# A change to a kernel

A Trainium2 kernel in raw Bass. Each change is traced through the code before it is run; then its result is given, and at the end why.

## The inputs

From the reference program:

~~~python
D_MODEL = 1024
BATCH = 1
SEQ = 256
DEPTH = 2
N_A_LAYERS = DEPTH // 2
N_B_LAYERS = DEPTH - N_A_LAYERS
RMS_EPS = 1e-6
RWKV_HEAD = 64
RWKV_HEADS = D_MODEL // RWKV_HEAD
LORA_DECAY = 64
LORA_AAA = 64
LORA_MV = 32
LORA_GATE = 160
LNX_EPS = 64e-5
ATT_HEAD = 64
HEADS_PER_GROUP = D_MODEL // ATT_HEAD
DILATED_GROUPS = ((128, 1), (512, 4), (2048, 16))
N_GROUPS = len(DILATED_GROUPS)
BLOCK = 128
ROPE_THETA = 10000.0
Q_WIDTH = N_GROUPS * HEADS_PER_GROUP * ATT_HEAD
O_WIDTH = HEADS_PER_GROUP * ATT_HEAD
D_FF = -(-8 * D_MODEL // (3 * 256)) * 256
kernel_name = "yoco_rwkv7_dilated_window_hybrid"
_drawn_inputs = setup_inputs
def setup_inputs(seed: int = 0) -> dict:
    key = jax.random.key(seed)
    ks = iter(jax.random.split(key, 64))
    D, NA, NB = D_MODEL, N_A_LAYERS, N_B_LAYERS
    nrm = lambda shape, scale: jax.random.normal(next(ks), shape, jnp.float32) * scale
    gain = lambda shape: 1.0 + nrm(shape, 0.02)
    return {
        "x": nrm((BATCH, SEQ, D), 1.0),
        "a_norm_g": gain((NA, D)),
        "a_mu": jax.random.uniform(next(ks), (NA, 6, D), jnp.float32),
        "a_w_r": nrm((NA, D, D), D ** -0.5),
        "a_w_k": nrm((NA, D, D), D ** -0.5),
        "a_w_v": nrm((NA, D, D), D ** -0.5),
        "a_w0": jax.random.uniform(next(ks), (NA, D), jnp.float32, -6.5, -1.5),
        "a_w1": nrm((NA, D, LORA_DECAY), D ** -0.5),
        "a_w2": nrm((NA, LORA_DECAY, D), 0.1 * LORA_DECAY ** -0.5),
        "a_a0": nrm((NA, D), 0.1),
        "a_a1": nrm((NA, D, LORA_AAA), D ** -0.5),
        "a_a2": nrm((NA, LORA_AAA, D), 0.5 * LORA_AAA ** -0.5),
        "a_v0": nrm((NA - 1, D), 0.1),
        "a_v1": nrm((NA - 1, D, LORA_MV), D ** -0.5),
        "a_v2": nrm((NA - 1, LORA_MV, D), 0.5 * LORA_MV ** -0.5),
        "a_g1": nrm((NA, D, LORA_GATE), D ** -0.5),
        "a_g2": nrm((NA, LORA_GATE, D), LORA_GATE ** -0.5),
        "a_k_k": 0.85 + nrm((NA, D), 0.05),
        "a_k_a": 1.0 + nrm((NA, D), 0.05),
        "a_r_k": -0.04 + nrm((NA, RWKV_HEADS, RWKV_HEAD), 0.02),
        "a_lnx_g": gain((NA, D)),
        "a_lnx_b": nrm((NA, D), 0.01),
        "a_w_o": nrm((NA, D, D), D ** -0.5),
        "kv_norm_g": gain((D,)),
        "w_kv": nrm((D, 2 * Q_WIDTH), D ** -0.5),
        "k_norm_g": gain((N_GROUPS, ATT_HEAD)),
        "b_norm_g": gain((NB, D)),
        "b_w_q": nrm((NB, D, Q_WIDTH), D ** -0.5),
        "b_q_norm_g": gain((NB, N_GROUPS, ATT_HEAD)),
        "b_w_o": nrm((NB, O_WIDTH, D), O_WIDTH ** -0.5),
        "f_norm_g": gain((DEPTH, D)),
        "f_w_gu": nrm((DEPTH, D, 2 * D_FF), D ** -0.5),
        "f_w_down": nrm((DEPTH, D_FF, D), D_FF ** -0.5),
    }
def setup_inputs(seed=0):
    import zlib
    import numpy as np
    out = dict(_drawn_inputs(seed))
    spreads = {}
    factors = {'a_w1': 8.0,
     'a_w2': 8.0,
     'a_lnx_g': 5.291,
     'a_lnx_b': 8.0,
     'kv_norm_g': 8.0,
     'k_norm_g': 8.0,
     'b_norm_g': 8.0,
     'b_q_norm_g': 8.0,
     'f_norm_g': 2.877}
    for name, (base, spread) in spreads.items():
        noise = np.random.default_rng([zlib.crc32(name.encode()), seed]).standard_normal(out[name].shape)
        drawn = base * np.exp(spread * noise) if base else spread * noise
        out[name] = __import__('jax').numpy.asarray(drawn.astype(out[name].dtype))
    for name, factor in factors.items():
        out[name] = (out[name] * factor).astype(out[name].dtype)
    return out
~~~

## The kernel

This version passes the check below. Parts that the changes do not touch are left out, as marked.

~~~python
import math
import numpy as np
import concourse.bass as bass
from concourse import mybir
from contextlib import ExitStack
F32 = mybir.dt.float32
I32 = mybir.dt.int32
F32R = mybir.dt.float32r
ALU = mybir.AluOpType
ACT = mybir.ActivationFunctionType
AX = mybir.AxisListType
P = 128
D, T = 1024, 256
KT, RT = D // P, T // P
# ... lines 15 to 26 left out
ROWS = ["mu0", "mu1", "mu2", "mu3", "mu4", "mu5", "w0", "a0", "k_k", "k_a", "r_k", "lnx_g", "lnx_b", "norm_g"]
NR = len(ROWS)
# ... lines 29 to 70 left out
def program(nc, ins, out):
    ctx = ExitStack()
    with ctx:
        def sb(name, shape, dt=F32):
            return ctx.enter_context(nc.sbuf_tensor(name, shape, dt))
        def sem(name):
            return ctx.enter_context(nc.semaphore(name))
# ... lines 78 to 87 left out
        par = sb("par", [P, KT, NR])
# ... lines 89 to 104 left out
        pl = sb("pl", [P, 2, 2])
# ... lines 106 to 108 left out
        raws.enter_context(nc.sbuf_tensor("under_x_lo", [P, 2 * KT * T], F32))
# ... lines 110 to 114 left out
        y_hi, y_lo = (first.enter_context(nc.sbuf_tensor(n, [P, 2, T], F32R)) for n in ("y_hi", "y_lo"))
# ... lines 116 to 127 left out
        bank = [ctx.enter_context(nc.psum_tensor(f"bank{i}", [P, 512], F32)) for i in range(3)]
# ... lines 129 to 133 left out
        bank = [b[:, :] for b in bank]
        names = {}
        def S(name):
            if name not in names:
                names[name] = sem(name)
            return names[name]
# ... lines 140 to 181 left out
        gT = cg.take(512)
        bv = nrm
# ... lines 184 to 192 left out
        yT = cg.take(512, "p (n t) -> p n t", n=2)
        scratch0 = work[:, WORK - D:WORK]
        tri = C("tri").bitcast(I32).rearrange("p (m t) -> p m t", m=4)
        levels = C("levels").rearrange("p (l b t) -> p l b t", l=LEVELS - 3, b=2)
        BLK = (slice(0, HD), slice(HD, P))
        QUARTERS = [slice(b * QB, (b + 1) * QB) for b in range(P // QB)]
        PAIRS = ((QUARTERS[0], QUARTERS[1]), (QUARTERS[2], QUARTERS[3]))
        corners = [v.rearrange("p (u t) -> p u t", u=4) for v in (flat_k, kkr.rearrange("p n t -> p (n t)"))]
        NGRP = D // 256
        xr_hi, xk_hi = (x_hi[:, i, :].rearrange("p (k t) -> p k t", k=KT) for i in range(2))
        xr_lo, xk_lo, xv_lo = (x_lo[:, i, :].rearrange("p (k t) -> p k t", k=KT) for i in range(3))
        xv_hi = xv_hi_[:, :].rearrange("p (k t) -> p k t", k=KT)
        vw_hi = vw_hi_[:, :]
# ... lines 206 to 212 stand in the diff
        second = ExitStack()
        def sb2(name, shape, dt=F32):
            return second.enter_context(nc.sbuf_tensor(name, shape, dt))
        wsp = sb2("wsp", [P, 2, 2, 3072], F32R)
        hsp = sb2("hsp", [P, 2, KT * T], F32R)
        asp = sb2("asp", [P, 2, 2, T], F32R)
        fhn = sb2("fhn", [P, RT, D])
        sg = sb2("sg", [P, 2, T])
        am = sb2("am", [P, T])
        squared = sb2("squared", [P, D])
        PASSES = ((0, 0), (0, 1), (1, 0))
        side = rows[:, 0:512].rearrange("p (m t) -> p m t", m=2)
# ... lines 225 to 232 left out
        def sbv(name, shape):
            h = sb(name, shape)
            return h[tuple(slice(0, n) for n in shape)]
# ... lines 236 to 263 left out
        OUT_BANKS = (0, 1, 3, 2)
# ... lines 265 to 306 left out
        def _(sp):
# ... lines 308 to 333 left out
            for it in range(1, NGRP):
# ... lines 335 to 346 left out
            sp.wait_ge(S("pe_wo"), NGRP * 4 - 4)
            load_out(NGRP - 1)
# ... lines 349 to 368 left out
            sp.wait_ge(S("pe_r"), NGRP)
# ... lines 370 to 406 left out
            for i in range(4):
                r, cols_ = i // 2, slice(i % 2 * 512, (i % 2 + 1) * 512)
# ... lines 409 to 412 left out
        def _(pe):
# ... lines 414 to 495 left out
            def turn_output(it, chunks=range(2), b=2):
                pe.wait_ge(S("dve_on"), it * 2 + (chunks[-1] - 1))
                for n in range(2):
                    for c in chunks:
                        m = pe.transpose(bank[b][:, (2 * n + c) * P:(2 * n + c + 1) * P], on[:, c, n, :], ident)
                m.then_inc(S("pe_on"), 1)
            def product_o(it, tiles=range(RT), done=0, halves_=range(2)):
                if it < NGRP:
                    pe.wait_ge(S("dve_mix_lo"), it * 6)
                    pe.wait_ge(S("dve_y_lo"), it)
                else:
                    pe.wait_ge(S("dve_y"), it + done)
                    if tiles[0] == 0:
# ... lines 509 to 516 stand in the diff
                            if it == NGRP:
                                w = wmix[:, 3, :].rearrange("p (n d) -> p n d", n=2)[:, n, cut]
                                m = mm(o, yT[:, n, r * P:(r + 1) * P], w, n == 0, n == 1)
                                continue
                            w_parts = [v.rearrange("p (n d) -> p n d", n=2)[:, n, cut] for v in (ow_hi, mix_lo[:, 3, :])]
                            for c, a in PASSES:
                                m = mm(o, (y_hi, y_lo)[c][:, n, r * P:(r + 1) * P], w_parts[a], n == 0 and a + c == 0, n == 1 and c == 1)
                        m.then_inc(S("pe_wo"), 1)
            def second_rank(it):
                pe.wait_ge(s_l2, it * 64 + 64)
                for n in range(2):
                    mw = mm(bank[0][:, n * T:(n + 1) * T], wa2[0:LW, n * P:(n + 1) * P], twa[0:LW, :])
                    ma = mm(bank[1][:, n * T:(n + 1) * T], wa2[LW:P, n * P:(n + 1) * P], twa[LW:P, :])
                mw.then_inc(S("pe_z"), 1)
                ma.then_inc(S("pe_z"), 1)
            def group(it, behind=True, ahead=True):
                def next_keys(v):
# ... lines 534 to 540 stand in the diff
                def sums_of_squares():
                    pe.wait_ge(S("act_sq"), it + 1)
                    for i in range(4):
                        m = mm(bank[3][:, 2 * i:2 * i + 2], sq[:, i // 2, i % 2 * P:(i % 2 + 1) * P], halves[:, 0:P:HD])
                    m.then_inc(S("pe_ss"), 1)
                def turn_norms():
                    pe.wait_ge(S("act_rn"), it + 1)
                    for i in range(4):
                        m = pe.transpose(bank[3][:, i * P:(i + 1) * P], rn[:, i * P:(i + 1) * P], ident)
                    m.then_inc(S("pe_rn"), 1)
                if behind:
                    second_rank(it)
                if behind:
                    pe.wait_ge(S("dve_x_lo"), 4)
                    pe.wait_ge(S("dve_mix_lo"), it * 6 - 2)
# ... lines 556 to 565 left out
                    turn_norms()
                    project(4, 0, xr, "pe_r", (2, 3))
                if not behind:
                    pe.wait_ge(s_wm[2], 16)
                    pe.wait_ge(S("dve_mix"), 2)
                def values(quarters):
                    if behind:
                        project_parts(6, 2, vw_hi, (xv_hi, xv_lo), "pe_v", quarters)
                    else:
                        project(6, 2, xv, "pe_v", quarters)
                early = EARLY
                if behind:
                    pe.wait_ge(S("dve_v_lo"), it * 2 + 2)
# ... lines 579 to 592 stand in the diff
                        if c == 1:
                            pe.wait_ge(S("act_mats"), it * 8 + read)
                        for nn in range(2):
                            for h in range(2):
                                hp = slice(h * HD, (h + 1) * HD)
                                m = mm(bank[banks[h]][:, nn * 256:(nn + 1) * 256], src[hp, nn, c * P:(c + 1) * P],
                                       ar[hp, nn, c, :, :].rearrange("p m t -> p (m t)"))
                                if nn == 1:
# ... lines 601 to 609 stand in the diff
                        m.then_inc(S("pe_tk"), 1)
                    elif l in (2, 3):
                        n = l - 2
                        pe.wait_ge(S("act_lora"), 5)
                        if n == 0:
                            pe.wait_ge(S("dve_rkr"), it + 1)
                            if behind:
                                pe.wait_ge(S("dve_xadd"), it * 4)
                            mm(bank[7], halves, rkr.rearrange("p n t -> p (n t)")).then_inc(S("pe_bonus"), 1)
                        mm(bank[5][:, n * T:(n + 1) * T], g2s[:, 0, n * P:(n + 1) * P], tg[:, 0, :], True, False)
                        m = mm(bank[5][:, n * T:(n + 1) * T], g2s[:, 1, n * P:(n + 1) * P], tg[:, 1, :], False, True)
                        if n == 1:
                            m.then_inc(S("pe_g"), 1)
# ... lines 623 to 626 left out
                                m = pe.transpose(bank[6][:, (2 * c + n) * P:(2 * c + n + 1) * P],
                                                 vT[:, n * T + c * P:n * T + (c + 1) * P], ident)
                        m.then_inc(S("pe_tv"), 1)
                    elif l == 5:
                        pe.wait_ge(S("act_vn"), it * 2 + 1)
                        pe.wait_ge(S("pool_M"), it * 2 + 1)
                        for u in range(4):
                            m = mm(bank[6][:, u * HD:(u + 1) * HD], M[:, u, 2, :], Vn[:, 0, u // 2, (u % 2) * HD:(u % 2 + 1) * HD])
                        m.then_inc(S("pe_z0"), 1)
                def quarter(b, u):
                    return b[:, u % 4 * QB:(u % 4 + 1) * QB]
                for l in range(1, LEVELS - 1):
                    corner = l == LEVELS - 2
# ... lines 640 to 646 stand in the diff
                                m = mm(quarter(bank[q], u)[o, :], w, Tq[i, u, :])
                        m.then_inc(S("pe_X"), 1)
                        if l == 1 and q == 0:
                            values_fill(0)
                    if l == 1:
                        pe.wait_ge(S("dve_mats"), it * 4 + 4)
                        pe.wait_ge(S("act_mats"), it * 8 + 8)
                    for q in range(2):
                        pe.wait_ge(S("dve_X"), it * 12 + 2 * l + q - 1)
                        for u in range(4 * q, 4 * q + 4):
                            for o, i in PAIRS if corner else zip(BLK, BLK):
                                m = mm(quarter(bank[2 + q], u)[o, :], (Xq if corner else Xc)[i, u, :], Uc[i, u, :])
                        m.then_inc(S("pe_U"), 1)
# ... lines 660 to 693 left out
                for u in range(4):
                    hh = slice((u % 2) * HD, (u % 2 + 1) * HD)
# ... lines 696 to 713 left out
                if not ahead:
                    turn_output(NGRP, [0])
                pe.wait_ge(S("act_uu"), it * 2 + 2)
                for n in range(2):
                    mm(bank[6][:, n * P:(n + 1) * P], ar[:, n, 1, 1, :], St[:, n, :], True, False)
                    for h in range(2):
                        u = 2 * n + h
                        hh = slice(h * HD, (h + 1) * HD)
# ... lines 722 to 734 left out
            group(0, behind=False)
            for it in range(1, NGRP):
                group(it, ahead=it < NGRP - 1)
            product_o(NGRP, [0])
            keep_clock(1, 4)
            turn_output(NGRP, [1], 3)
            keep_clock(6, 4)
            product_o(NGRP, [1], 1, [0])
            turn_half_rows(0, 0)
            product_o(NGRP, [1], 1, [1])
            def ffn(layer):
                base = layer * NF
                def high_rows(f, b, r):
                    cut = slice(r * P, (r + 1) * P)
                    pe.wait_ge(S("dve_hsp"), 4 * layer + 2 * r + 2)
                    pe.wait_ge(S("act_gu_hi"), f + (base + 1))
                    for m_ in range(2):
                        o = gu_bank(b, m_).rearrange("p (s t) -> p s t", s=2)[:, :, cut]
                        for k in range(KT):
                            mm(o, gus[b][:, 0, k, m_, :], hparts[:, :, k, cut], r == 0 and k == 0, False)
                def low_weights(b, m_, cut=slice(0, T)):
                    for k in range(KT):
                        m = mm(gu_bank(b, m_)[:, cut], gus[b][:, 1, k, m_, :], hparts[:, 0, k, cut], False, k == KT - 1 and cut.stop == T)
                    if cut.stop == T:
# ... lines 759 to 783 left out
                if layer > 0:
                    turn_half_rows(2 * RT, 1)
                    pe.wait_ge(S("dve_gu_lo"), base + 1)
                    for m_ in range(2):
                        low_weights(0, m_, slice(0, P))
                for f in range(2):
                    high_rows(f, f, 1)
                    pe.wait_ge(S("dve_gu_lo"), f + (base + 1))
                    for m_ in range(2):
                        low_weights(f, m_, slice(P if layer > 0 and f == 0 else 0, T))
# ... lines 794 to 834 left out
            def product_out(r, j, ks):
                for k in ks:
                    piece, high = wo_at(j, k)
                    pe.wait_ge(S("dve_wo_lo"), piece + 1)
                    o, cut = bank[OUT_BANKS[2 * r + j]], slice(r * P, (r + 1) * P)
                    mm(o, oT[:, k, cut], high, k == 0, False)
                    mm(o, oT_lo[:, k, cut], high, False, False)
                    m = mm(o, oT[:, k, cut], wmix_low[:, k, j * 512:(j + 1) * 512], False, k == KT - 1)
                if KT - 1 in ks:
                    m.then_inc(S("pe_awo"), 1)
            def heads(p, b):
# ... lines 846 to 884 left out
                def scores():
# ... lines 886 to 891 left out
                    for r in range(RT):
                        for g in range(1, NG):
                            for e in range(2):
                                same = slice(r * P + e * HD, r * P + (e + 1) * HD)
# ... lines 896 to 953 left out
        def _(act):
# ... lines 955 to 965 left out
            def half_squares(stage, r, halves_=range(2)):
                for j in halves_:
                    i = 2 * r + j
                    if stage == 0:
                        act.wait_ge(S("dve_xadd"), 4 * NGRP - 4 + i + 1)
# ... lines 971 to 978 left out
                    cols = slice(j * 512, (j + 1) * 512)
# ... lines 980 to 988 left out
            for r in range(RT):
                act.wait_ge(S("pe_turned"), 2 * r + 2)
                for q in range(4):
                    m = A(hT[:, 4 + q, r * P:(r + 1) * P], bank[2 * r + 1][:, q * P:(q + 1) * P], ACT.Copy, scale=par[:, 4 + q, NR - 1:NR])
                m.then_inc(S("act_turned"), 1)
            act.wait_ge(s_lora, 32)
            for k in range(KT):
                m = A(a1m[:, k, :], a1s[:, k, :], ACT.Copy, scale=par[:, k, 4:5])
# ... lines 997 to 999 left out
            for s_ in range(4):
                part = slice(32 * s_, 32 * s_ + 32)
# ... lines 1002 to 1013 left out
            def group(it, behind=True, ahead=True):
                if behind:
# ... lines 1016 to 1025 left out
                if not behind:
# ... lines 1027 to 1037 left out
                def decays():
                    act.wait_ge(S("dve_G"), it + 1)
                    A(En.rearrange("p (q t) -> p q t", q=4), Gc[:, :, 1:129], ACT.Exp, scale=KAPPA).then_inc(S("act_E"), 1)
                    if behind:
# ... lines 1042 to 1050 left out
                if behind:
# ... lines 1052 to 1054 left out
                if behind:
                    act.wait_ge(S("dve_y"), it)
                    if it > 1:
                        act.wait_ge(S("pe_wo"), it * 4 - 4)
                    A(y_hi[:, :, :], yT[:, :, :], ACT.Copy).then_inc(S("act_y_hi"), 1)
                if not behind:
                    decays()
                if not behind:
# ... lines 1063 to 1070 left out
                if ahead:
                    act.wait_ge(s_wm[1], it * 16 + 32)
                    A(kw_hi, wmix[:, 1, :], ACT.Copy).then_inc(S("act_mix_hi"), 1)
                if not behind:
# ... lines 1075 to 1077 left out
                if not ahead:
# ... lines 1079 to 1083 left out
                if ahead:
                    act.wait_ge(s_wm[0], it * 16 + 32)
                    A(rw_hi, wmix[:, 0, :], ACT.Copy).then_inc(S("act_mix_hi"), 1)
                if ahead:
# ... lines 1088 to 1091 left out
                if not ahead:
# ... lines 1093 to 1097 left out
                if behind:
                    act.wait_ge(S("dve_y"), it)
                A(gT, bank[5], ACT.Copy).then_inc(S("act_g"), 1)
# ... lines 1101 to 1115 left out
                for c in range(2):
                    if c == 1 and not ahead:
                        square_output(NGRP, 0)
# ... lines 1119 to 1123 left out
                    if ahead and c == 0:
                        act.wait_ge(s_wm[2], it * 16 + 32)
                        A(vw_hi, wmix[:, 2, :], ACT.Copy).then_inc(S("act_vw_hi"), 1)
                if ahead:
                    A(small[:, 63:64], onec[:, 0:1], ACT.Sigmoid)
                    square_output(it + 1, 0)
            group(0, behind=False)
            for it in range(1, NGRP):
                group(it, ahead=it < NGRP - 1)
            square_output(NGRP, 1)
# ... lines 1134 to 1138 left out
            def ffn(layer):
# ... lines 1140 to 1194 left out
                if layer == 0:
                    act.wait_ge(S("pe_wo"), NGRP * 4)
# ... lines 1197 to 1229 left out
            def heads(p, b, follow=True):
# ... lines 1231 to 1248 left out
                def copy_v(r):
# ... lines 1250 to 1255 left out
                    scaled(lo, slice(0, 2 * P), of(lo, slice(0, 2)), lo)
                    A(Vs[r][up, :].rearrange("p (b n) -> p b n", n=P)[:, 0:3:2, :], of(up, slice(0, 3, 2)), ACT.Copy, scale=root_of[r][up, :])
                    scaled(up, slice(P, 2 * P), of(lo, slice(2, 3)), lo)
                    scaled(lo, slice(2 * P, 3 * P), of(up, slice(1, 2)), up).then_inc(S("act_Vs"), 1)
# ... lines 1260 to 1299 left out
        def _(dve):
            def tt(o, a, b, op):
                return dve.tensor_tensor(o, a, b, op)
            def stt(o, a, s, b, op0, op1):
                return dve.scalar_tensor_tensor(o, a, s, b, op0, op1)
            chain = S("dve_step")
            class Seq:
# ... lines 1307 to 1312 left out
                def mark(self, m):
                    m.then_inc(chain, 1)
                    if self.it is None:
                        self.n += 1
                    else:
                        self.k += 1
                def sync(self):
                    if self.it is None:
                        dve.wait_ge(chain, self.n)
                    else:
                        dve.wait_ge(chain, self.it * self.per + (self.n + self.k))
# ... lines 1324 to 1328 left out
            def step(m):
                q.mark(m)
# ... lines 1331 to 1334 left out
            for hp in (slice(LG - P, HD), slice(HD, P)):
                q.mark(dve.memset(g2s[hp, 1, :], 0.0))
            def scale_rows(o, gi, count, r, name):
                dve.wait_ge(s_gain[gi], count)
                stt(o[:, r, :], x[:, r, :], small[:, 4 + r:5 + r], gain[:, gi, :], ALU.mult, ALU.mult).then_inc(S(name), 1)
            def mean_row(stage, r):
                dve.wait_ge(S("act_hs"), 4 * stage + (r + 3 if stage == 1 else 2 * r + 2))
                dve.tensor_scalar(small[:, 2 + r:3 + r], small[:, 8 + 2 * r:9 + 2 * r], small[:, 9 + 2 * r:10 + 2 * r], RMS_EPS,
                                  ALU.add, ALU.add).then_inc(S("dve_ms"), 1)
            def scale_half(stage, r, j, o, gi, count, name):
                dve.wait_ge(s_gain[gi], count)
                dve.wait_ge(S("pool_rs"), (stage + 1) * RT + r + 1)
                cols = slice(j * 512, (j + 1) * 512)
                stt(o[:, r, cols], x[:, r, cols], small[:, 4 + r:5 + r], gain[:, gi, cols], ALU.mult, ALU.mult).then_inc(S(name), 1)
# ... lines 1349 to 1353 left out
            dve.tensor_scalar(small[:, 2:3], small[:, 0:1], 1.0 / D, RMS_EPS, ALU.mult, ALU.add).then_inc(S("dve_ms"), 1)
            dve.wait_ge(s_x[1], 16)
            step(dve.tensor_tensor_reduce(hn[:, 1, 512:D], x[:, 1, 512:D], x[:, 1, 512:D], 1.0 / D, 0.0, ALU.mult, ALU.add, small[:, 8:9]))
            dve.wait_ge(S("act_ss"), 2)
            dve.tensor_scalar(small[:, 3:4], small[:, 1:2], small[:, 8:9], RMS_EPS, ALU.add, ALU.add).then_inc(S("dve_ms"), 1)
            dve.wait_ge(S("pool_rs"), 1)
            dve.tensor_scalar(hn[:, 0, :], x[:, 0, :], small[:, 4:5], None, ALU.mult).then_inc(S("dve_hn0"), 1)
            dve.wait_ge(S("pe_par"), 1)
            dve.tensor_copy(par[:, :, :], bank[7][:, 0:KT * NR].rearrange("p (k n) -> p k n", k=KT)).then_inc(S("dve_par"), 1)
            dve.wait_ge(S("pool_rs"), 2)
            dve.tensor_scalar(hn[:, 1, 0:512], x[:, 1, 0:512], small[:, 5:6], None, ALU.mult).then_inc(S("dve_hn0"), 1)
            dve.wait_ge(S("dve_par"), 1)
            ka = ROWS.index("k_a")
            def group_columns(it):
                two = bass.ds(it * 2, 2)
                q.mark(dve.tensor_copy(pg[:, :, 0:NR], par[:, two, :]))
                q.sync()
                dve.tensor_copy(pg[:, :, NR:NR + 1].rearrange("p n o -> p (n o)"), omk[:, two]).then_inc(S("dve_pg"), 1)
            for r in range(RT):
                dve.wait_ge(S("pe_turned"), 2 * r + 1)
                for k in range(4):
                    m = dve.tensor_scalar(hT[:, k, r * P:(r + 1) * P], bank[2 * r][:, k * P:(k + 1) * P], par[:, k, NR - 1:NR], None, ALU.mult)
                m.then_inc(S("dve_turned"), 1)
            dve.wait_ge(S("dve_turned"), 2)
            def difference(k0, n):
                ks = slice(k0, k0 + n)
                dve.tensor_scalar(dT[:, ks, 0:1], hT[:, ks, 0:1], -1.0, None, ALU.mult)
                step(tt(dT[:, ks, 1:T], hT[:, ks, 0:T - 1], hT[:, ks, 1:T], ALU.subtract))
            def mix(i, dst, name, k0=0, n=KT):
                for k in range(k0, k0 + n):
                    m = stt(dst[:, k, :], dT[:, k, :], par[:, k, i:i + 1], hT[:, k, :], ALU.mult, ALU.add)
# ... lines 1385 to 1392 left out
            step(dve.tensor_scalar(omk[:, :], par[:, :, ka], -1.0, 1.0, ALU.mult, ALU.add))
# ... lines 1394 to 1407 left out
            def low_part(dst, src, hi, done):
                tt(dst, src, hi.bitcast(F32), ALU.subtract).then_inc(S(done), 1)
            def gu_lo(f, b, base):
                dve.wait_ge(S("act_gu_hi"), f + (base + 1))
                low_part(wsp[:, 1 - b, 1, 0:2048], raw[b][:, 0:2048], wsp[:, 1 - b, 0, 0:2048], "dve_gu_lo")
            def norm_output(it, c, meanwhile=None, squaring=None):
                o = bank[(3, 6)[c]][:, 0:T].rearrange("p (u i) -> p u i", u=4)
                cut = slice(c * T, (c + 1) * T)
                st = [gsm[:, 8 * i + 4 * c:8 * i + 4 * c + 4] for i in range(6)]
                dve.wait_ge(S("pe_o"), it * 2 + (c - 1))
                step(dve.tensor_reduce(st[1], o, AX.X, ALU.add))
                step(dve.tensor_scalar(st[2], st[1], 1.0 / HD, None, ALU.mult))
                wide_ = [st[i].rearrange("p (u o) -> p u o", o=1).broadcast_to([P, 4, HD]) for i in (2, 5)]
                occ = oc[:, cut].rearrange("p (u i) -> p u i", u=4)
                tt(occ, o, wide_[0], ALU.subtract).then_inc(S("dve_oc"), 1)
                if squaring:
                    squaring()
                dve.wait_ge(S("act_osq"), it * 2 + (c - 1))
                step(dve.tensor_reduce(st[3], osq[:, cut].rearrange("p (u i) -> p u i", u=4), AX.X, ALU.add))
                dve.tensor_scalar(st[4], st[3], 1.0 / HD, LNX_EPS, ALU.mult, ALU.add).then_inc(S("dve_var"), 1)
                if meanwhile:
# ... lines 1429 to 1434 stand in the diff
                dve.wait_ge(S("pe_on"), it + (c or 0))
                y, bo, ga = yT[:, :, cut], *(v.rearrange("p (n t) -> p n t", n=2)[:, :, cut] for v in (bv, gT))
                for n in range(2):
                    m = stt(y[:, n, :], bank[b].rearrange("p (n t) -> p n t", n=2)[:, n, cut], pl[:, n, 0:1], ga[:, n, :], ALU.mult, ALU.mult)
                step(m)
                tt(y, y, bo, ALU.add).then_inc(S("dve_y"), 1)
            def add_output(it, quarters=range(4)):
                for i in quarters:
                    dve.wait_ge(S("pe_wo"), it * 4 + (i - 3))
                    xv_ = x[:, i // 2, (i % 2) * 512:(i % 2 + 1) * 512]
                    tt(xv_, bank[(WO_BANKS if it < NGRP else WO_LAST)[i]], xv_, ALU.add).then_inc(S("dve_xadd"), 1)
            def group(it, behind=True, ahead=True):
                two = bass.ds(it * 2, 2)
                def scans():
                    dve.wait_ge(S("act_sz"), it + 1)
                    for n in range(2):
                        for c in range(2):
                            m = dve.tensor_tensor_scan(Gs[:, 2 * n + c, 1:129], onec[:, :], sz[:, n, c * P:(c + 1) * P], 0.0, ALU.mult, ALU.add)
                    q.mark(m)
                def low_half(kind, h):
# ... lines 1455 to 1458 left out
                    cut = HALVES[h]
                    low_part(dst[:, cut], raw_[:, cut], hi[:, cut], "dve_x_lo" if kind[0] == "x" else "dve_mix_lo")
                def low_values():
                    if not behind:
                        dve.wait_ge(S("act_x_hi"), 3)
                        dve.wait_ge(S("pe_v"), 1)
                        for cut in HALVES:
                            low_part(x_lo[:, 2, cut], xv.rearrange("p k t -> p (k t)")[:, cut], xv_hi_[:, cut], "dve_v_lo")
                    dve.wait_ge(S("act_vw_hi"), it + 1)
                    for cut in HALVES:
                        low_part(mix_lo[:, 2, cut], wmix[:, 2, cut], vw_hi[:, cut], "dve_v_lo")
                def low_key_weights(h):
                    dve.wait_ge(S("act_mix_hi"), it * 3 + 1)
                    low_half("kw", h)
# ... lines 1473 to 1476 left out
                if behind:
# ... lines 1478 to 1483 left out
                step(tt(Gc[:, :, :], Gs[:, :, :], Gs[:, :, 64:65].broadcast_to([P, 4, 129]), ALU.subtract))
                g0 = Gc.rearrange("p (n c) t -> p n c t", n=2)
                g1 = Gs.rearrange("p (n c) t -> p n c t", n=2)
                tt(gsm[:, 0:2], g0[:, :, 0, 128], g1[:, :, 1, 64], ALU.add).then_inc(S("dve_G"), 1)
# ... lines 1488 to 1493 left out
                if behind:
                    guard_squares()
                dve.wait_ge(S("act_sa"), it + 1)
                for n in range(2):
                    m = dve.tensor_scalar(t1[:, n, :], sa[:, n, :], pgc(n, "k_a"), pg[:, n, NR:NR + 1], ALU.mult, ALU.add)
                step(m)
                arf = ar.rearrange("p n c m t -> p (n c) m t")
                def receptances():
                    dve.wait_ge(S("pe_r"), it + 1)
                    for n in range(2):
                        m = stt(rkr[:, n, :], bank[4][:, n * T:(n + 1) * T], pgc(n, "r_k"), kT_[:, n, :], ALU.mult, ALU.mult)
                    m.then_inc(S("dve_rkr"), 1)
                    dve.wait_ge(S("act_E"), it * 3 + 3)
                    tt(arf[:, :, 1, :], v4(bank[4]), E1[:, :, 1:129], ALU.mult)
                if not behind:
                    mix(3, xv, "dve_mix")
                    dve.wait_ge(S("pe_grest"), 1)
                    for hp in (slice(LG - P, HD), slice(HD, P)):
                        q.mark(dve.memset(tg[hp, 1, :], 0.0))
                    q.sync()
                else:
                    invert_norms()
                dve.wait_ge(S("pe_k"), it + 1)
                dve.wait_ge(S("act_sq"), it + 1)
                step(tt(flat(kT_), bank[7], flat(t1), ALU.mult))
                lg = ROWS.index("lnx_g")
                def unit_keys():
                    dve.wait_ge(S("pe_rn"), it + 1)
                    step(tt(kn, flat(kkr), bank[3], ALU.mult))
                    q.mark(tt(bb, kn, flat(sa), ALU.mult))
                def decayed_keys():
# ... lines 1525 to 1535 stand in the diff
                    guard_squares()
                    invert_norms()
                    dve.wait_ge(S("act_x_hi"), 1)
                    dve.wait_ge(S("pe_k"), 1)
                    low_half("xk", 0)
                    unit_keys()
                    decayed_keys()
                if not behind:
                    dve.wait_ge(S("act_E"), 3)
                stt(arf[:, :, 0, :], v4(kn), -1.0, E1[:, :, 0:128], ALU.mult, ALU.mult)
                if not behind:
                    receptances()
                q.sync()
                tt(flat(bP), bb, En, ALU.mult).then_inc(S("dve_scaled"), 1)
                if not behind:
# ... lines 1551 to 1557 stand in the diff
                if not behind:
                    dve.wait_ge(S("pool_zeros"), 3)
                for c in range(2):
                    for h in range(2):
                        dve.wait_ge(S("pe_mats"), it * 8 + (4 * c + h + 1))
                        dve.copy_predicated(M[:, 4 * c + h:4 * c + 4:2, 0:2, :], tri.rearrange("p (u m) t -> p u m t", u=2),
                                            bank[MB[h]].rearrange("p (u m t) -> p u m t", u=2, m=2)).then_inc(S("dve_mats"), 1)
                    dve.wait_ge(S("dve_mats"), it * 4 + (2 * c + 2))
                    us = slice(4 * c, 4 * c + 4)
                    step(dve.tensor_reduce(Tq[:, us, :], M[:, us, 0, :].rearrange("p u (b t) -> p u t b", t=QB), AX.X, ALU.add))
                    tt(Uc[:, us, :], Tq[:, us, :], C("first").rearrange("p (o t) -> p o t", o=1).broadcast_to([P, 4, QB]), ALU.mult).then_inc(S("dve_U"), 1)
# ... lines 1569 to 1575 stand in the diff
                        low_half("xr", 0)
                for l in range(1, LEVELS - 1):
                    for h in range(2):
                        us = slice(4 * h, 4 * h + 4)
                        dve.wait_ge(S("pe_X"), it * 12 + 2 * l + h - 1)
                        if l < LEVELS - 2:
                            tt(Xc[:, us, :].rearrange("p u (b t) -> p u b t", b=2),
                               bank[h][:, 0:P].rearrange("p (u o t) -> p u o t", u=4, o=1).broadcast_to([P, 4, 2, QB]),
                               levels[:, l - 1:l, :, :].broadcast_to([P, 4, 2, QB]), ALU.mult).then_inc(S("dve_X"), 1)
                        else:
                            dve.tensor_copy(Xq[:, us, :], bank[h][:, 0:P].rearrange("p (u t) -> p u t", u=4)).then_inc(S("dve_X"), 1)
                    for h in range(2):
                        us = slice(4 * h, 4 * h + 4)
                        dve.wait_ge(S("pe_U"), it * 12 + 2 * l + h - 1)
                        new = bank[2 + h][:, 0:P].rearrange("p (u t) -> p u t", u=4)
                        if l < LEVELS - 2:
                            tt(Uc[:, us, :], new, Uc[:, us, :], ALU.add).then_inc(S("dve_U"), 1)
                            dve.wait_ge(S("dve_U"), it * 12 + 2 * l + h + 1)
                            turn_blocks(h)
                        else:
# ... lines 1596 to 1603 stand in the diff
                        q.mark(tt(bv, bank[7], vT, ALU.mult))
                dve.wait_ge(S("act_g"), it + 1)
                q.sync()
                for n in range(2):
# ... lines 1608 to 1613 stand in the diff
                if not ahead:
                    gu_lo(0, 0, 0)
                if not behind:
                    low_half("xr", 1)
                if ahead:
                    low_query_weights()
                    dve.wait_ge(S("act_mix_hi"), it * 3 + 3)
                    low_half("ow", 0)
                    if behind:
                        low_half("ow", 1)
                dve.wait_ge(S("pe_S"), it + 1)
                for n in range(2):
                    m = stt(St[:, n, :], bank[2][:, n * P:(n + 1) * P], gsm[:, 2 + n:3 + n], halves, ALU.mult, ALU.mult)
                m.then_inc(S("dve_S"), 1)
                norm_output(it + 1, 0, None if behind else lambda: low_half("ow", 1), low_values if ahead else None)
            group(0, behind=False)
            for it in range(1, NGRP):
                group(it, ahead=it < NGRP - 1)
            def dn_lo(f, b, base):
                dve.wait_ge(S("act_dn_hi"), f + (base + 1))
                low_part(wsp[:, 1 - b, 1, 2048:3072], raw[b][:, 2048:3072], wsp[:, 1 - b, 0, 2048:3072], "dve_dn_lo")
            def half_lo(p, u):
                dve.wait_ge(S("act_w_hi"), p * UNITS + (u + 1))
                low_part(wpj[:, u % 2, 1, :], rawh[u % RAWS], wpj[:, u % 2, 0, :], "dve_w_lo")
            gate_output(NGRP, 0)
            norm_output(NGRP, 1, lambda: add_output(NGRP, [0]))
            add_output(NGRP, [1])
            gate_output(NGRP, 1)
            def add_out(i):
                dve.wait_ge(S("pe_awo"), i + 1)
                xv_ = x[:, i // 2, (i % 2) * 512:(i % 2 + 1) * 512]
                tt(xv_, bank[OUT_BANKS[i]], xv_, ALU.add).then_inc(S("dve_awo"), 1)
            def add_sum(layer, n):
# ... lines 1647 to 1649 left out
                tt(xv_, bank[2 * r + j], xv_, ALU.add).then_inc(S("dve_ffn"), 1)
            def ffn(layer):
                base = layer * NF
                def rows_lo(r):
                    for j in range(2):
                        dve.wait_ge(S("act_hsp"), 4 * layer + 2 * r + j + 1)
                        part = [hparts[:, s_, 4 * j:4 * j + 4, r * P:(r + 1) * P] for s_ in range(2)]
                        low_part(part[1], bank[2 * r + j].rearrange("p (q t) -> p q t", q=4), part[0], "dve_hsp")
                if layer == 0:
                    half_norm(0, 0, 1, 16)
                    add_output(NGRP, [2])
                    rows_lo(0)
                    add_output(NGRP, [3])
# ... lines 1663 to 1678 left out
                def product(f, b, later=True):
                    for m_, (total, done) in enumerate(((gsum, "dve_gs"), (usum, "dve_us"))):
# ... lines 1681 to 1683 left out
                        tt(total, gu_bank(b, m_)[:, 0:T], side[:, m_, :], ALU.add).then_inc(S(done), 1)
                    dve.wait_ge(S("act_sg"), f + (base + 1))
                    dve.wait_ge(S("dve_us"), f + (base + 1))
                    step(tt(am[:, :], sg[:, b, :], usum, ALU.mult))
                    step(dve.tensor_copy(asp[:, b, 0, :], am[:, :]))
                    low_part(asp[:, b, 1, :], am[:, :], asp[:, b, 0, :], "dve_act")
# ... lines 1690 to 1710 left out
            def rows_lo(parts, banks, n0, tiles):
                for i in tiles:
# ... lines 1713 to 1715 left out
                    low_part(part[1], of_residue(banks[2 * r + j]), part[0], "dve_aturned")
            def gain_half(n):
                r, j = JOIN_TURNS[n]
                cols = slice(j * 512, (j + 1) * 512)
                dve.wait_ge(S("dve_ffn"), n + 1)
                tt(ahn[:, r, cols], x[:, r, cols], gain[:, 0, cols], ALU.mult).then_inc(S("dve_ahn"), 1)
            def gain_row(r):
                tt(ahn2[:, r, :], x[:, r, :], gain[:, 1, :], ALU.mult).then_inc(S("dve_ahn"), 1)
# ... lines 1724 to 1744 left out
            def heads(p, b, follow=True):
                def mean_squares(w, r):
                    j = 2 * w + r
                    dve.wait_ge(S("act_asq"), p * 4 + (j + 1))
                    dve.tensor_reduce(MS[j % 2], asq.rearrange("p (g d) -> p g d", g=6), AX.X, ALU.add).then_inc(S("dve_ass"), 1)
                    dve.wait_ge(S("dve_ass"), p * 4 + (j + 1))
                    dve.tensor_scalar(MV[j % 2], MS[j % 2], 1.0 / HD, RMS_EPS, ALU.mult, ALU.add).then_inc(S("dve_av"), 1)
                def norm_rotate(w, r):
# ... lines 1753 to 1757 left out
                    tt(akn.rearrange("p g h d -> p (g h) d"), akr[:, j, :].rearrange("p (g d) -> p g d", g=6),
                       rs, ALU.mult).then_inc(S("dve_kn"), 1)
                    dve.wait_ge(S("dve_kn"), p * 4 + (j + 1))
                    cosb = rot[:, w, 0, r, :, :].rearrange("p g (o d) -> p g o d", o=1).broadcast_to([P, NG, 2, HD])
                    q.mark(tt(am1[:, :, :, :], akn[:, :, :, :], cosb, ALU.mult))
                    for c, d in ((0, 32), (32, 0)):
                        sinb = rot[:, w, 1, r, :, c:c + 32].rearrange("p g (o d) -> p g o d", o=1).broadcast_to([P, NG, 2, 32])
                        m = tt(am2[:, :, :, c:c + 32], akn[:, :, :, d:d + 32], sinb, ALU.mult)
                    step(m)
                    tt(akr[:, j, :], am1.rearrange("p g h d -> p (g h d)"), am2.rearrange("p g h d -> p (g h d)"), ALU.add).then_inc(S("dve_kr"), 1)
                def mask_max(r, h):
# ... lines 1769 to 1771 left out
                    dve.tensor_tensor_reduce(pr[r][:, h, :], SCORES[r][h], C(f"mask{r}"), 1.0, 3.0 * NEG, ALU.add, ALU.max,
                                             asm[:, i:i + 1]).then_inc(S("dve_sm"), 1)
                    dve.wait_ge(S("dve_sm"), b * 4 + (i + 1))
                    dve.tensor_scalar(asm[:, 4 + i:5 + i], asm[:, i:i + 1], -SCALE, None, ALU.mult).then_inc(S("dve_nm"), 1)
                def normalise(r):
# ... lines 1777 to 1779 left out
                    for h in range(2):
                        i = 2 * r + h
                        dve.tensor_scalar(pr[r][:, h, :], pr[r][:, h, :], asm[:, 12 + i:13 + i], None, ALU.mult).then_inc(S("dve_pn"), 1)
                def out_lo(r):
                    dve.wait_ge(S("act_oT"), b * 2 + (r + 1))
                    hi, lo = (tokens_of(v[:, b, :], r) for v in (oT, oT_lo))
                    low_part(lo, OUT[r].rearrange("p (e i) -> p e i", e=2), hi, "dve_oT")
                def wo_low(i):
                    dve.wait_ge(S("act_wo_hi"), i + 1)
                    low_part(wo_part(i, wmix_low), wo_part(i, wo_v), wo_hi[i], "dve_wo_lo")
# ... lines 1790 to 1818 left out
        def _(pool):
# ... lines 1820 to 1835 left out
            for it in range(NGRP):
                for h in range(2):
                    us = slice(4 * h, 4 * h + 4)
# ... lines 1839 to 1845 left out
            def tables(w):
                for r in range(RT):
                    cosr = C("cos")[:, r * HD:(r + 1) * HD].rearrange("p (o d) -> p o d", o=1)
                    sinr = C("sin")[:, r * HD:(r + 1) * HD].rearrange("p (o d) -> p o d", o=1)
                    pool.tensor_tensor(rot[:, w, 0, r, :, :], qkg[:, w, :, :], cosr.broadcast_to([P, NG, HD]), ALU.mult).then_inc(S("pool_rot"), 1)
                    for a, b in ((0, 32), (32, 0)):
                        pool.tensor_tensor(rot[:, w, 1, r, :, a:a + 32], qkg[:, w, :, b:b + 32],
                                           sinr[:, :, a:a + 32].broadcast_to([P, NG, 32]), ALU.mult).then_inc(S("pool_rot"), 1)
# ... lines 1854 to 1883 left out
~~~

## The check

Each version is built for the chip and then run in the instruction-level simulator with its race detector on. The run must end, and the outputs must be finite and agree with the reference within bounds. A version can fail by a data race, a semaphore race, a deadlock, NaN or inf, wrong values, a read of memory that it has not written, or a refusal by the build. The simulator fills memory that was never written with NaN and refuses most reads of bytes that still belong to an earlier tile.

## Change 1, to the kernel above

~~~diff
--- before.py
+++ after.py
@@ -206,7 +206,7 @@
         mix_lo = wmix_low[:, :, :].rearrange("p a d -> p (a d)").rearrange("p (i n) -> p i n", i=4)
         rw_hi, kw_hi, ow_hi = x_hi[:, 2, :], w_hi[:, 0, :], w_hi[:, 1, :]
         HALVES = (slice(0, KT * T // 2), slice(KT * T // 2, KT * T))
-        WO_BANKS, WO_LAST = (0, 1, 7, 0), (0, 1, 5, 7)
+        WO_BANKS, WO_LAST = (0, 1, 7, 5), (0, 1, 5, 7)
         EARLY = 2
         MB, MK = (3, 4), (2, 5)
         first.close()
@@ -509,8 +509,6 @@
                         pe.wait_ge(s_wm[3], it * 16)
                 for r in tiles:
                     for j in halves_:
-                        if r == 1 and j == 1 and it < NGRP:
-                            pe.wait_ge(S("dve_xadd"), it * 4 - 3)
                         o = bank[(WO_BANKS if it < NGRP else WO_LAST)[2 * r + j]]
                         for n in range(2):
                             cut = slice(j * 512, (j + 1) * 512)
@@ -534,7 +532,8 @@
                     if ahead:
                         if v == 0:
                             pe.wait_ge(S("dve_x_lo"), 2)
-                            pe.wait_ge(S("dve_mix_lo"), it * 6 + 2)
+                        if v < 2:
+                            pe.wait_ge(S("dve_mix_lo"), it * 6 + v + 1)
                         project_parts(7, 1, kw_hi, (xk_hi, xk_lo), "pe_k", [v])
                     else:
                         keep_clock((4, 4, 4, 3)[v], 7)
@@ -579,14 +578,13 @@
                 values(range(early - 1))
                 if behind:
                     turn_norms()
-                    values([early - 1])
+                    values(range(early - 1, 4))
                     pe.wait_ge(S("act_sa"), it + 1)
-                    product_o(it, [0])
                 pe.wait_ge(S("dve_scaled"), it + 1)
                 for c in range(2):
                     if c == 1:
                         if behind:
-                            product_o(it, [1])
+                            product_o(it, [0])
                         else:
                             values([early - 1])
                     for banks, src, read in ((MB, bP, 2), (MK, kP, 4)):
@@ -601,9 +599,15 @@
                                     m.then_inc(S("pe_mats"), 1)
                 def values_fill(l):
                     if l == 0:
-                        values(range(early, 3))
+                        if behind:
+                            product_o(it, [1], halves_=[0])
+                        else:
+                            values(range(early, 3))
                     elif l == 1:
-                        values(range(max(early, 3), 4))
+                        if behind:
+                            product_o(it, [1], halves_=[1])
+                        else:
+                            values(range(max(early, 3), 4))
                         for j, src in enumerate((kP, bP)):
                             for n in range(2):
                                 m = pe.transpose(bank[4][:, (2 * j + n) * P:(2 * j + n + 1) * P], src[:, n, 0:P], ident)
@@ -640,7 +644,7 @@
                     for q in range(2):
                         pe.wait_ge(S("dve_T"), it * 10 + 2 * l + q - 1)
                         if l == 1 and q == 0 and behind:
-                            pe.wait_ge(S("dve_xadd"), it * 4)
+                            pe.wait_ge(S("dve_xadd"), it * 4 - 2)
                         for u in range(4 * q, 4 * q + 4):
                             for i, o in PAIRS if corner else zip(BLK, BLK):
                                 w = corners[q][i, u % 4, o] if corner else M[i, u, 0, o]
@@ -1429,6 +1433,12 @@
                     meanwhile()
                 dve.wait_ge(S("pool_ors"), it * 2 + (c - 1))
                 tt(on[:, c, :, :].rearrange("p n (h i) -> p (n h) i", h=2), occ, wide_[1], ALU.mult).then_inc(S("dve_on"), 1)
+            def gate_turned(it):
+                dve.wait_ge(S("pe_on"), it)
+                for n in range(2):
+                    cut = slice(n * T, (n + 1) * T)
+                    m = stt(yT[:, n, :], bank[2][:, cut], pl[:, n, 0:1], gT[:, cut], ALU.mult, ALU.mult)
+                q.mark(m)
             def gate_output(it, c=None):
                 cut = slice(0, T) if c is None else slice(c * P, (c + 1) * P)
                 b = 3 if c == 1 else 2
@@ -1525,11 +1535,8 @@
                     dve.wait_ge(S("act_E"), it * 3 + 1)
                     tt(v4(flat(kP)), v4(flat(kT_)), v4(En), ALU.mult)
                 if behind:
-                    gate_output(it)
-                    q.mark(dve.tensor_copy(pl[:, :, :], par[:, two, lg:lg + 2]))
+                    gate_turned(it)
                     decayed_keys()
-                    dve.wait_ge(S("act_y_hi"), it)
-                    low_part(y_lo[:, :, :], yT[:, :, :], y_hi[:, :, :], "dve_y_lo")
                     receptances()
                     unit_keys()
                 else:
@@ -1551,7 +1558,11 @@
                     q.mark(dve.tensor_copy(pl[:, :, :], par[:, two, lg:lg + 2]))
                     low_half("xk", 1)
                 if behind:
-                    add_output(it, [0, 1])
+                    q.sync()
+                    tt(yT.rearrange("p n t -> p (n t)"), yT.rearrange("p n t -> p (n t)"), bv, ALU.add).then_inc(S("dve_y"), 1)
+                    q.mark(dve.tensor_copy(pl[:, :, :], par[:, two, lg:lg + 2]))
+                    dve.wait_ge(S("act_y_hi"), it)
+                    low_part(y_lo[:, :, :], yT[:, :, :], y_hi[:, :, :], "dve_y_lo")
                 def turn_blocks(h):
                     dve.transpose(Tq[:, 4 * h:4 * h + 4, :].rearrange("p u t -> p (u t)"),
                                   Uc[:, 4 * h:4 * h + 4, :].rearrange("p u t -> p (u t)")).then_inc(S("dve_T"), 1)
@@ -1569,7 +1580,7 @@
                     dve.wait_ge(S("dve_U"), it * 12 + c + 1)
                     turn_blocks(c)
                     if behind and c == 0:
-                        add_output(it, [2, 3])
+                        add_output(it, [0, 1])
                     if not behind and c == 0:
                         dve.wait_ge(S("act_x_hi"), 2)
                         dve.wait_ge(S("pe_r"), 1)
@@ -1596,8 +1607,10 @@
                             for o, i in PAIRS:
                                 m = dve.tensor_copy(Us[o, us, i], new[o])
                             m.then_inc(S("dve_U"), 1)
-                    if ahead and l in (1, 2):
-                        low_key_weights(l - 1)
+                    if behind and l == 1:
+                        add_output(it, [2, 3])
+                    if ahead and l == 2:
+                        low_key_weights(0)
                     if l == 3:
                         dve.wait_ge(S("pe_bonus"), it + 1)
                         dve.wait_ge(S("act_v"), it + 1)
@@ -1608,6 +1621,8 @@
                     cut = slice(n * T, (n + 1) * T)
                     m = stt(bv[:, cut], bv[:, cut], pl[:, n, 1:2], gT[:, cut], ALU.add, ALU.mult)
                 q.mark(m)
+                if ahead:
+                    low_key_weights(1)
                 for h in range(2):
                     dve.wait_ge(S("pe_X"), it * 12 + 11 + h)
                     dve.tensor_copy(Xc[HD:P, 4 * h:4 * h + 4, :], bank[h][HD:P, 0:256].rearrange("p (u t) -> p u t", u=4)).then_inc(S("dve_X"), 1)
~~~

### Trace

1. Hunks in order.
 - WO_BANKS[3] goes from bank 0 to bank 5.
 - `product_o` loses its `dve_xadd >= it*4-3` wait.
 - `next_keys` waits `dve_mix_lo` at it*6+1 for v=0 and at it*6+2 for v=1.
 - On PE, in the behind groups, all value quarters (bank 6) go before the mats. `product_o(it,[0])` goes to c==1, and row 1 is split over `values_fill(0)` (bank 7) and `values_fill(1)` (bank 5).
 - The X wait at l==1 becomes `dve_xadd >= it*4-2`.
 - On DVE, new `gate_turned` (yT, bank 2, pl, gT) replaces `gate_output(it)`. The bv add, the `pl` copy and y_lo move after `dve_scaled`.
 - `add_output` [0,1] moves to c==0 and [2,3] to the end of l==1.
 - `low_key_weights(0)` moves to l==2 and (1) to after the bv gating.

2. Bank 5: who holds it when row 1, half 1 is written? MK=(2,5) writes it for c=0 and c=1. The printed readers of MB on DVE are `copy_predicated(... bank[MB[h]])`; none reads MK there, so ACT evacuates bank 5. Before U at l==1, PE waits `act_mats >= it*8+8`, all eight of the group. The call site of `values_fill(1)` is left out. Fills run by level, with fill 0 printed inside l==1 after X, so fill 1 comes at or after that place. With the call after U, the ACT reads are complete.

3. Who writes bank 5 next? At l==2 the g product goes to bank[5]. Its n==0 branch first runs `pe.wait_ge(S("dve_xadd"), it * 4)`, printed above both the bonus and the g matmuls. Group 1 gives 4, group 2 gives 8, group 3 gives 12. DVE adds four per group from it=1, so the value it*4 is exactly the add of half 3. That wait closes banks 7 and 5 together.

4. Banks 0 and 1: `product_o(it,[0])` fills them at c==1. `add_output(it,[0,1])` waits `pe_wo` it*4-3 and it*4-2. X at l==1, q==0 overwrites bank 0 after `dve_xadd >= it*4-2`. For it=1 this is 2, for it=2 it is 6 and for it=3 it is 10; each is the count after exactly two adds. Bank 1 is written by q==1, later on the same PE queue. The removed it*4-3 wait protected bank 0 against its second use, which no longer exists.

5. Bank 7, row 1, half 0, in fill 0: the keys there were read by `step(tt(flat(kT_), bank[7], ...))` before `dve_scaled`, and DVE had waited for `act_sq`. PE waited `dve_scaled >= it+1` before any mats. Closed.

6. Can PE and DVE wait on each other? PE issues the c=0 mats, then waits `dve_y_lo >= it`. DVE reaches y_lo after `dve_scaled` without needing mats. DVE then does the c=0 masks on `pe_mats` it*8+1 and +2, U, the transpose, and waits `pe_wo` it*4-2, which PE issues before its c=1 mats. At l==1, DVE adds [2,3] only after `turn_blocks(h)` for both halves, so the `dve_T` values needed by l==2 are already posted. PE's fill 1 does not depend on those adds, and fill 2 does. No cycle in these lines.

7. ACT: its y_hi copy waits `dve_y >= it`. DVE now first passes `receptances()` (`pe_r`, `act_E >= it*3+3`) and `unit_keys()` (`pe_rn >= it+1`, hence `act_rn`). Would ACT produce E and rn only after the copy? The printed `decays()` call after y_hi is for `not behind`. For the behind groups, lines 1016-1025 and 1052-1054 are left out, and they stand ahead of the copy. Nothing printed puts `act_E` or `act_rn` behind it. This remains open on hidden lines.

8. `gate_turned`: the bank[2] slice, the `pl[:, n, 0:1]` scalar and `gT[:, cut]` have one PSUM tensor input, which the Trainium skill's PSUM page allows on VectorE. Shapes are [P,256] throughout. Layout: `yT[:, n, :]` matches columns n*T to (n+1)*T. PE overwrites bank 2 with MK only after `dve_scaled`, and `q.sync()` before bP covers the marked gate.

9. Is yT ordered? The gate is marked, `q.sync()` is taken again before the in-place add with bv, and `dve_y` fires from the add. The y_lo subtraction waits `act_y_hi`, and that copy waited `dve_y`. The VectorE page says the DRAIN does not make a same-engine read after write safe; here semaphores do. Old y_hi and y_lo are freed by ACT's `pe_wo >= it*4-4`; for it=1 there is no older product. The marks number two before (`step(m)`, the `pl` copy) and two now.

10. `pl` and gT: the `pl` copy comes after the sync that completes the gate's reads, and its mark is synced before `pl[:, n, 1:2]` is used. ACT rewrites gT after `dve_y >= it`, later than the gate's read. bv is nrm; does anything write nrm between the old and the new add? No printed line does: the new span writes kP, rkr, `ar`, kn, bb and bP. Their possible aliasing is in left-out lines.

11. `dve_mix_lo` order stays kw0, kw1, rw0, rw1, ow0, ow1. Quarter 0 now needs only kw half 0, if a quarter is four k tiles; HALVES is four k tiles each, so quarter 0 fits half 0 and v=1 waits for both. The body of `project_parts` is left out. For kw1, DVE now waits first on `act_g`, hence on `pe_g` of fill 3, and on the last U. A cycle would need `next_keys(1)` ahead of the last `pe_U`; its calls are left out, and bank 7 is held by bonus until l==3.

12. Values: the quarters follow `dve_v_lo >= it*2+2` (it=1: 4, two for x and two for weights). Quarter 0 already wrote bank 6 before them, so the bank is free. `product_o` counts stay four `pe_wo` increments a group, and the row split gives it*4-1 and it*4.

13. Last group: wsp belongs to the phase after `first.close()`. DVE's `gu_lo(0, 0, 0)` comes after all adds, hence after `pe_wo` 12. ACT's early writes of that phase (1079-1083, 1093-1097) and the reload of ow_hi have left-out waits. The row 1 product now runs later than before, so a wait there on something older than `pe_wo` would race, but no printed line shows one.

14. Weighing: the riskiest new access is the product in bank 5. It is closed in front by `act_mats >= it*8+8` and behind by `dve_xadd >= it*4` at fill 2. The semaphore values match exactly, and the yT chain is fully ordered. What remains is a possible ACT cycle around y_hi (a hang) or a wsp overlap in the last group, both resting on unseen lines. The forecast is a pass.

Verdict before the run: it passes the check (chance of passing: 72 in 100).

### Result

The version passed the check. It also gave the right result on a Trainium2 chip.

## Why change 1 passed

A near version failed with a data race:

~~~text
PsumBankConflict: PSUM bank conflict (core 0): PE WRITE(bank2) and the earlier DVE READ(bank2) both use PSUM bank 2, partitions 0-31, and nothing orders them: the earlier instruction is DVE instruction #187 and engine PE is only synchronized with DVE instructions through #185.
[cut]
~~~

From that version to this one:

~~~diff
--- before.py
+++ after.py
@@ -1434,4 +1434,10 @@
                 dve.wait_ge(S("pool_ors"), it * 2 + (c - 1))
                 tt(on[:, c, :, :].rearrange("p n (h i) -> p (n h) i", h=2), occ, wide_[1], ALU.mult).then_inc(S("dve_on"), 1)
+            def gate_turned(it):
+                dve.wait_ge(S("pe_on"), it)
+                for n in range(2):
+                    cut = slice(n * T, (n + 1) * T)
+                    m = stt(yT[:, n, :], bank[2][:, cut], pl[:, n, 0:1], gT[:, cut], ALU.mult, ALU.mult)
+                q.mark(m)
             def gate_output(it, c=None):
                 cut = slice(0, T) if c is None else slice(c * P, (c + 1) * P)
@@ -1530,4 +1536,5 @@
                     tt(v4(flat(kP)), v4(flat(kT_)), v4(En), ALU.mult)
                 if behind:
+                    gate_turned(it)
                     decayed_keys()
                     receptances()
@@ -1552,5 +1559,6 @@
                     low_half("xk", 1)
                 if behind:
-                    gate_output(it)
+                    q.sync()
+                    tt(yT.rearrange("p n t -> p (n t)"), yT.rearrange("p n t -> p (n t)"), bv, ALU.add).then_inc(S("dve_y"), 1)
                     q.mark(dve.tensor_copy(pl[:, :, :], par[:, two, lg:lg + 2]))
                     dve.wait_ge(S("act_y_hi"), it)
~~~

Bank 2 holds the transposed output of the previous group until DVE gates it. PE then reuses it for the `MK = (2, 5)` products, and the only printed wait before the first of them (c=0) that covers this DVE read is `pe.wait_ge(S("dve_scaled"), it + 1)`. The read must therefore be complete when `dve_scaled` fires. In this version `gate_turned(it)` runs before `decayed_keys()`, its last read is marked, and `q.sync()` stands before `tt(flat(bP), bb, En, ALU.mult).then_inc(S("dve_scaled"), 1)`. Of the gate, only the SBUF add with `bv`, which touches no bank, comes after the increment.

The near version called the whole `gate_output(it)` after `dve_scaled`, so its two reads of bank 2 followed the increment that PE waits on. The message fits: PE is synchronized with DVE through #185, while the read is #187. Likely #185 is the `dve_scaled` instruction and #187 the second gate read, with the PE write being the c=0 `kP` product; the message does not name them. The rule comes from the message and the PSUM page: two engines on one bank and quadrant need an ordering.

The trace in hindsight. The forecast was right. Step 8 decided it: "PE overwrites bank 2 with MK only after `dve_scaled`", with `q.sync()` covering the marked gate. Step 14 ranked bank 5 as the riskiest access, while the near version broke on bank 2; both were closed. The recounted values hold: `dve_xadd` 4, 8, 12 and 2, 6, 10, `dve_v_lo` 4, and `pe_wo` 12 in the last group. Steps 2, 7, 10, 11 and 13 rested partly on left-out lines. The pass settles the feared hangs around `act_y_hi` and `next_keys(1)`, and reports no race over `wsp`, `nrm` or bank 5; the right result on the chip agrees.

To carry over. When part of a DVE step is moved past a semaphore increment that frees PSUM banks for PE, check that every PSUM read of that step is complete before the increment; only work that touches no freed bank may follow it.
